# A change to a kernel

A Trainium2 kernel in Tile. Each change is traced through the code before it is run; then its result is given, and at the end why.

## The inputs

From the reference program:

~~~python
D_MODEL = 1024
BATCH = 1
SEQ = 512
DEPTH = 2
DEC_BATCH = 8
DEC_SEQ = 1
PAST_LEN = 2048
PAGE_SIZE = 128
N_A_LAYERS = DEPTH // 2
N_B_LAYERS = DEPTH - N_A_LAYERS
HEAD_DIM = 64
N_HEADS = D_MODEL // HEAD_DIM
N_KV_HEADS = 4
GROUP = N_HEADS // N_KV_HEADS
ROT_DIM = HEAD_DIM // 4
ROPE_THETA = 500000.0
WINDOW = 128
BLOCK = 128
CONV_WIDTH = 3
FFN_HIDDEN = -(-8 * D_MODEL // (3 * 256)) * 256
PLE_DIM = 256
RMS_EPS = 1e-6
NEG_INF = -1e30
kernel_name = "yoco_shortconv_swa_sink_decoder_step"
_drawn_inputs = setup_inputs
def setup_inputs(seed: int = 0) -> dict:
    key = jax.random.key(seed)
    ks = iter(jax.random.split(key, 40))
    f32 = jnp.float32
    def nrm(shape, scale):
        return jax.random.normal(next(ks), shape, f32) * scale
    w_buf = min(WINDOW, PAST_LEN)
    qw = N_HEADS * HEAD_DIM
    kvw = N_KV_HEADS * HEAD_DIM
    return {
        "x_prompt": nrm((BATCH, SEQ, D_MODEL), 1.0),
        "x_sample": nrm((DEC_BATCH, DEC_SEQ, D_MODEL), 1.0),
        "state_conv": nrm((N_A_LAYERS, DEC_BATCH, CONV_WIDTH - 1, D_MODEL), 1.0),
        "cache_k_win": nrm((DEC_BATCH, w_buf, N_KV_HEADS, HEAD_DIM), 1.0),
        "cache_v_win": nrm((DEC_BATCH, w_buf, N_KV_HEADS, HEAD_DIM), 1.0),
        "p_prompt": nrm((DEPTH, BATCH, SEQ, PLE_DIM), 1.0),
        "p_sample": nrm((DEPTH, DEC_BATCH, DEC_SEQ, PLE_DIM), 1.0),
        "norm_mix_g": 1.0 + nrm((DEPTH, D_MODEL), 0.02),
        "norm_ffn_g": 1.0 + nrm((DEPTH, D_MODEL), 0.02),
        "norm_ple_g": 1.0 + nrm((DEPTH, D_MODEL), 0.02),
        "kv_norm_g": 1.0 + nrm((D_MODEL,), 0.02),
        "final_norm_g": 1.0 + nrm((D_MODEL,), 0.02),
        "conv_w_in": nrm((N_A_LAYERS, D_MODEL, 3 * D_MODEL), D_MODEL ** -0.5),
        "conv_w": nrm((N_A_LAYERS, CONV_WIDTH, D_MODEL), CONV_WIDTH ** -0.5),
        "conv_w_out": nrm((N_A_LAYERS, D_MODEL, D_MODEL), D_MODEL ** -0.5),
        "w_k": nrm((D_MODEL, kvw), D_MODEL ** -0.5),
        "w_v": nrm((D_MODEL, kvw), D_MODEL ** -0.5),
        "w_q": nrm((N_B_LAYERS, D_MODEL, qw), D_MODEL ** -0.5),
        "sinks": nrm((N_B_LAYERS, N_HEADS), 0.5),
        "w_o": nrm((N_B_LAYERS, qw, D_MODEL), qw ** -0.5),
        "ffn_w_gate": nrm((DEPTH, D_MODEL, FFN_HIDDEN), D_MODEL ** -0.5),
        "ffn_w_up": nrm((DEPTH, D_MODEL, FFN_HIDDEN), D_MODEL ** -0.5),
        "ffn_w_down": nrm((DEPTH, FFN_HIDDEN, D_MODEL), FFN_HIDDEN ** -0.5),
        "ple_w_proj": nrm((DEPTH, PLE_DIM, D_MODEL), PLE_DIM ** -0.5),
        "ple_w_gate": nrm((DEPTH, D_MODEL, D_MODEL), D_MODEL ** -0.5),
    }
def setup_inputs(seed=0):
    import zlib
    import numpy as np
    out = dict(_drawn_inputs(seed))
    spreads = {}
    factors = {'norm_ffn_g': 3.933,
     'norm_ple_g': 64.0,
     'kv_norm_g': 8.374,
     'final_norm_g': 7.779,
     'sinks': 24.807}
    for name, (base, spread) in spreads.items():
        noise = np.random.default_rng([zlib.crc32(name.encode()), seed]).standard_normal(out[name].shape)
        drawn = base * np.exp(spread * noise) if base else spread * noise
        out[name] = __import__('jax').numpy.asarray(drawn.astype(out[name].dtype))
    for name, factor in factors.items():
        out[name] = (out[name] * factor).astype(out[name].dtype)
    return out
~~~

## The kernel

This version passes the check below. Lines that stand in the diff are not repeated here, as marked.

~~~python
from contextlib import ExitStack
import numpy as np
import concourse.bacc as bacc
import concourse.bass as bass
import concourse.tile as tile
from concourse import mybir
from concourse.bass_utils import run_bass_kernel_spmd
F32 = mybir.dt.float32
F32R = mybir.dt.float32r
I32 = mybir.dt.int32
AF = mybir.ActivationFunctionType
ALU = mybir.AluOpType
AX = mybir.AxisListType
D = 1024
S = 512
NB = 8
T = S + NB
TH = T // 2
KD = D // 128
FF = 2816
MF = FF // 128
PLE = 256
KP = PLE // 128
HD = 64
NH = 16
NKV = 4
GR = NH // NKV
WIN = 128
PAST = 2048
ROT = 16
THETA = 500000.0
EPS = 1e-6
NEG = -1e30
N_MIX0, N_FFN0, N_PLE0, N_KV, N_MIX1, N_FFN1, N_PLE1, N_FIN = range(8)
def _program(nc, a, o):
    with tile.TileContext(nc) as tc, ExitStack() as ctx:
        cp = ctx.enter_context(tc.tile_pool(name="const", bufs=1))
        ap = ctx.enter_context(tc.tile_pool(name="acts", bufs=1))
        tp = ctx.enter_context(tc.tile_pool(name="temps", bufs=6))
# ... lines 40 to 47 stand in the diff
            G.dma_start(t, a[name])
# ... lines 49 to 72 stand in the diff
            return g8[:, k:k + 1] if n == N_MIX1 else gains[:, n, k:k + 1]
        def slot(tag, shape, dt, name):
            return ap.tile(shape, dt, tag=tag, name=name)
# ... lines 76 to 82 stand in the diff
                tag = DTAGS[i]
                i += 1
                w = 1 if tag[0] == "E" else 2
                t = slot(tag, [128, w, 2, T], F32R, f"{name}{tag}")
                out += [(t[:, q, 0, :], t[:, q, 1, :]) for q in range(w)]
            return out[:n]
        def split_to(pair, src):
            A.copy(pair[0], src)
            V.tensor_tensor(pair[1], src, pair[0].bitcast(F32), ALU.subtract)
# ... lines 92 to 151 stand in the diff
        def after(m, norm, nids, pairs):
            norm.add(m)
            for nid, pr in zip(nids, pairs):
# ... lines 155 to 171 stand in the diff
            w = [convw[:, q, j:j + 1] for q in range(3)]
            c = temp(f"c{j}")
            A.mul(c, u, w[2])
            V.scalar_tensor_tensor(c[:, 1:S], u[:, 0:S - 1], w[1], c[:, 1:S], ALU.mult, ALU.add)
            V.scalar_tensor_tensor(c[:, 2:S], u[:, 0:S - 2], w[0], c[:, 2:S], ALU.mult, ALU.add)
            V.scalar_tensor_tensor(c[:, S:], cstate[:, j, 1, :], w[1], c[:, S:], ALU.mult, ALU.add)
            V.scalar_tensor_tensor(c[:, S:], cstate[:, j, 0, :], w[0], c[:, S:], ALU.mult, ALU.add)
            G.tensor_copy(cs[:, j, :2 + NB], u[:, S - 2:])
            V.tensor_tensor(c, c, r, ALU.mult)
            pb = dense(a["w_in"][3 * j + 2], cx, f"pb{j}")
# ... lines 182 to 293 stand in the diff
                V.tensor_tensor_reduce(P[:, j, :w], ps[:, j, :w], mask[:, 256 - w:], 1.0, -3e38,
                                       ALU.add, ALU.max, mxs[:, j:j + 1])
            sk = sinkb[:, 8 * p + 4 * e:8 * p + 4 * e + 4]
            V.tensor_tensor(mxs, mxs, sk, ALU.max)
            nmx = sp.tile([128, 4], F32, tag="nmx", name=f"nmx{nm_}")
            V.tensor_scalar(nmx, mxs, -1.0, None, ALU.mult)
            es = sp.tile([128, 4], F32, tag="es", name=f"es{nm_}")
            V.tensor_tensor(es, sk, mxs, ALU.subtract)
            A.activation(es, es, AF.Exp)
            sm = sp.tile([128, 4], F32, tag="sm", name=f"sm{nm_}")
# ... lines 304 to 342 stand in the diff
            G.tensor_copy(ks[:, p, :, WIN], ksm[:, p, :])
        vc = slot("DP", [128, NB, 256], F32, "vc")
        nc.sync.dma_start(vc, a["vc"])
# ... lines 346 to 353 stand in the diff
            for j in range(4):
                for e in range(2):
                    rows = slice(e * HD, (e + 1) * HD)
                    c0 = 8 * p + 4 * e + j
                    G.tensor_copy(qe[rows, c0:c0 + 7 * 144 + 1:144], qsm[rows, 4 * p + j, :])
            for b in range(NB):
                TE.matmul(psx[:, :WIN + 1], qe[:, b * 128:(b + 1) * 128], ks[:, p, b, :WIN + 1],
                          start=(p == 0 and b == 0), stop=(p == 1 and b == NB - 1))
        mxs = sp.tile([128, 1], F32, tag="smx", name="smx")
        V.tensor_reduce(mxs, psx[:, :WIN + 1], AX.X, ALU.max)
        V.tensor_tensor(mxs, mxs, sinkr, ALU.max)
        nmx = sp.tile([128, 1], F32, tag="snm", name="snm")
        V.tensor_scalar(nmx, mxs, -1.0, None, ALU.mult)
# ... lines 367 to 385 stand in the diff
                          pts[:, b * 16 + 8 * p:b * 16 + 8 * p + 8], start=True, stop=True)
            nw = pts[:, 128:256].rearrange("p (b c) -> p b c", b=NB)[:, :, 8 * p:8 * p + 8]
            V.tensor_tensor(sov[:, p], nw, vsm[:, p, :].unsqueeze(2).broadcast_to([128, NB, 8]), ALU.mult)
        V.tensor_tensor(sov, sov, pso, ALU.add)
        for p, (oh, ol) in enumerate((o0, o1)):
            for e in range(2):
                rows = slice(e * HD, (e + 1) * HD)
# ... lines 393 to 399 stand in the diff
        fx = [xpair(k, f"fx1{k}") for k in range(KD)]
        nf = Norm("f1")
# ... lines 402 to 413 stand in the diff
    "kw": (128, 2, WIN + NB),
    "vw": (128, 2, WIN + NB),
    "kc": (128, 2, NB, WIN),
    "vc": (WIN - 1, NB, 256),
}
def _wtiles(w):
    kin, kout = w.shape[-2:]
    w = w.reshape(w.shape[:-2] + (kin // 128, 128, kout // 128, 128))
    n = w.ndim - 4
    return w.transpose(tuple(range(n)) + (n + 2, n + 1, n, n + 3))
def _fmajor(x):
    t, f = x.shape
    return x.reshape(t, f // 128, 128).transpose(2, 1, 0)
def _tables():
    half = ROT // 2
    inv = np.power(np.float64(THETA), -np.arange(half, dtype=np.float64) / half).astype(np.float32)
    pos = np.concatenate([np.arange(S), np.full(NB, PAST)]).astype(np.float32)
    ang = (pos[:, None] * inv[None, :]).astype(np.float64)
    cos, sin = np.cos(ang).astype(np.float32).T, np.sin(ang).astype(np.float32).T
    c = np.ones((128, T), np.float32)
    s = np.zeros((128, T), np.float32)
    for b in (0, HD):
        c[b:b + half], c[b + half:b + ROT] = cos, cos
        s[b:b + half], s[b + half:b + ROT] = -sin, sin
    q = np.arange(WIN)[:, None]
    k = np.arange(2 * WIN)[None, :]
    ok = (q + WIN - k >= 0) & (q + WIN - k <= WIN)
    return c, s, np.where(ok, 0.0, NEG).astype(np.float32)
def _layout(i):
    i = {k: np.asarray(v) for k, v in i.items()}
    r = {}
    r["xT"] = _fmajor(np.concatenate([i["x_prompt"][0], i["x_sample"][:, 0]], 0))
    r["pT"] = np.stack([_fmajor(np.concatenate([i["p_prompt"][l, 0], i["p_sample"][l, :, 0]], 0)) for l in range(2)])
    w_in = i["conv_w_in"][0].reshape(D, 3, KD, 128)[:, [1, 2, 0]]
    r["w_in"] = _wtiles(w_in.transpose(0, 2, 1, 3).reshape(D, 3 * D))
    r["w_out"] = _wtiles(i["conv_w_out"][0])
    r["w_gate"] = _wtiles(i["ffn_w_gate"])
    r["w_up"] = _wtiles(i["ffn_w_up"])
    r["w_down"] = _wtiles(i["ffn_w_down"])
    r["w_pgate"] = _wtiles(i["ple_w_gate"])
    r["w_proj"] = _wtiles(i["ple_w_proj"])
    r["w_k"] = _wtiles(i["w_k"])
    r["w_v"] = _wtiles(i["w_v"])
    wq = i["w_q"][0].reshape(D, 2, 2, GR, HD).transpose(0, 1, 3, 2, 4).reshape(D, D)
    r["w_q"] = _wtiles(wq)
    wo = i["w_o"][0].reshape(2, 2, GR, HD, D).transpose(0, 2, 1, 3, 4).reshape(D, D)
    r["w_o"] = _wtiles(wo)
    g = np.stack([i["norm_mix_g"][0], i["norm_ffn_g"][0], i["norm_ple_g"][0], i["kv_norm_g"],
                  i["norm_mix_g"][1], i["norm_ffn_g"][1], i["norm_ple_g"][1], i["final_norm_g"]])
    r["gains"] = g.reshape(8, KD, 128).transpose(2, 0, 1)
    r["convw"] = i["conv_w"][0].reshape(3, KD, 128).transpose(2, 0, 1)
    r["cstate"] = i["state_conv"][0].reshape(NB, 2, KD, 128).transpose(3, 2, 1, 0)
    r["kc"] = i["cache_k_win"].reshape(NB, WIN, 2, 128).transpose(3, 2, 0, 1)
    r["vc"] = i["cache_v_win"].reshape(NB, WIN, 256).transpose(1, 0, 2)
    r["sinkb"] = np.broadcast_to(i["sinks"][0], (128, NH))
    r["sinkr"] = np.tile(i["sinks"][0], NB).reshape(128, 1)
    r["ident"] = np.eye(128, dtype=np.float32)
    r["tabc"], r["tabs"], r["mask"] = _tables()
    return {k: np.ascontiguousarray(v) for k, v in r.items()}
def kernel(**inputs):
    arrays = _layout(inputs)
    nc = bacc.Bacc("TRN2", target_bir_lowering=False, num_devices=1)
    a = {k: nc.dram_tensor(f"in_{k}", v.shape, mybir.dt.from_np(v.dtype), kind="ExternalInput").ap()
         for k, v in arrays.items()}
    o = {k: nc.dram_tensor(f"out_{k}", s, F32, kind="ExternalOutput").ap() for k, s in _OUTS.items()}
    _program(nc, a, o)
    res = run_bass_kernel_spmd(nc, [{f"in_{k}": v for k, v in arrays.items()}], core_ids=[0]).results[0]
    res = {k: np.asarray(res[f"out_{k}"]) for k in _OUTS}
    y = res["y"].transpose(2, 1, 0).reshape(T, D)
    cs = res["cs"].transpose(2, 1, 0).reshape(2 + 2 * NB, D)
    kw = res["kw"].transpose(2, 1, 0).reshape(WIN + NB, NKV, HD)
    vw = res["vw"].transpose(2, 1, 0).reshape(WIN + NB, NKV, HD)
    ksw = res["kc"].transpose(2, 3, 1, 0).reshape(NB, WIN, NKV, HD)
    vsw = np.concatenate([res["vc"].transpose(1, 0, 2).reshape(NB, WIN - 1, NKV, HD), vw[WIN:][:, None]], 1)
    c = np.ascontiguousarray
    return (c(y[:S][None]), c(y[S:][:, None]), c(cs[:2][None, None]),
            c(np.stack([cs[2 + NB:], cs[2:2 + NB]], 1)[None]),
            c(kw[:WIN][None]), c(vw[:WIN][None]), c(ksw), c(vsw))
~~~

## The check

Each version is built for the chip and then run in the instruction-level simulator with its race detector on. The run must end, and the outputs must be finite and agree with the reference within bounds. A version can fail by a data race, a semaphore race, a deadlock, NaN or inf, wrong values, a read of memory that it has not written, or a refusal by the build. The simulator fills memory that was never written with NaN and refuses most reads of bytes that still belong to an earlier tile. Tile gives a tile its slot at its first write; tiles of one tag take their slots in the order in which the code first writes them, while other ready work may be reordered; a deadlock over slots is found when the kernel is built. The race detector takes semaphore waits and drains, with what follows from them, as order. Queue order serves between TensorE's matmuls and transposes, except in the row-tile case below; on another engine it does not order a compute instruction's write after an earlier compute instruction's read, whatever the distance. It also counts as data races, when nothing orders them, two engines on one PSUM bank and 32-partition quadrant, reads included; two matmuls from different row tiles of one tiling mode into one bank and quadrant; and two Pool instructions in which different Q7 cores both read or both write the same 16 partitions, the cores being counted from each operand's start partition. A wait on an engine's compute instruction covers its earlier compute instructions. Most reads of SBUF or PSUM bytes last written under another tensor's name are refused, padding included.

## Change 1, to the kernel above

~~~diff
--- before.py
+++ after.py
@@ -40,8 +40,8 @@
         sp = ctx.enter_context(tc.tile_pool(name="small", bufs=4))
         wr = ctx.enter_context(tc.tile_pool(name="wraw", bufs=3))
         wp = ctx.enter_context(tc.tile_pool(name="wpair", bufs=4))
-        pp = ctx.enter_context(tc.tile_pool(name="ps2", bufs=3, space=bass.MemoryType.PSUM))
-        pq = ctx.enter_context(tc.tile_pool(name="ps1", bufs=2, space=bass.MemoryType.PSUM))
+        pp = ctx.enter_context(tc.tile_pool(name="ps2", bufs=1, space=bass.MemoryType.PSUM))
+        pq = ctx.enter_context(tc.tile_pool(name="ps1", bufs=1, space=bass.MemoryType.PSUM))
         V, A, G, TE = nc.vector, nc.scalar, nc.gpsimd, nc.tensor
         def const(name, shape):
             t = cp.tile(shape, F32, tag=name, name=name)
@@ -49,24 +49,20 @@
             return t
         def temp(name, dt=F32, shape=None):
             return tp.tile(shape or [128, T], dt, tag="t", name=name)
+        banks = {"tags": "ABC", "i": 0}
         def ps2(name):
-            return pp.tile([128, 2, 512], F32, tag="ps2", name=name)
+            tags = banks["tags"]
+            banks["i"] += 1
+            return pp.tile([128, 2, 512], F32, tag=tags[banks["i"] % len(tags)], name=name)
+        def ps1(name, shape=None):
+            return pq.tile(shape or [128, 512], F32, tag="b", bufs=1, name=name)
         def halves(t):
             return t.rearrange("p (a c) -> p a c", a=2)
+        gains = const("gains", [128, 8, KD])
         h = [cp.tile([128, T], F32, tag=f"h{k}", name=f"h{k}") for k in range(KD)]
-        for k in range(KD):
-            (nc.sync if k % 2 == 0 else A).dma_start(h[k], a["xT"][:, k, :])
-        gains = const("gains", [128, 8, KD])
-        ones = cp.tile([128, 128], F32, tag="ones", name="ones")
+        nc.sync.dma_start(h[0], a["xT"][:, 0, :])
+        ones = cp.tile([128, 1], F32, tag="ones", name="ones")
         G.memset(ones, 1.0 / D)
-        convw = const("convw", [128, 3, KD])
-        cstate = const("cstate", [128, KD, 2, NB])
-        ident = const("ident", [128, 128])
-        tabc = const("tabc", [128, T])
-        tabs = const("tabs", [128, T])
-        mask = const("mask", [128, 2 * WIN])
-        sinkb = const("sinkb", [128, NH])
-        sinkr = const("sinkr", [128, 1])
         g8 = cp.tile([128, KD], F32, tag="g8", name="g8")
         V.tensor_scalar(g8, gains[:, N_MIX1, :], HD ** -0.5, None, ALU.mult)
         def gain(n, k):
@@ -76,7 +72,7 @@
         def xpair(i, name):
             t = slot(f"X{i}", [128, 2, T], F32R, name)
             return t[:, 0, :], t[:, 1, :]
-        DTAGS = ["D0", "D1", "E0", "E1"] + [f"D{i}" for i in range(3, 11)]
+        DTAGS = ["E2", "E3", "E4", "E5", "E0", "E1"] + [f"D{i}" for i in range(3, 11)]
         def dpairs(n, first, name):
             out, i = [], first
             while len(out) < n:
@@ -92,60 +88,89 @@
         def prep(pair, n, k):
             A.mul(pair[0], h[k], gain(n, k))
             V.scalar_tensor_tensor(pair[1], h[k], gain(n, k), pair[0].bitcast(F32), ALU.mult, ALU.subtract)
-        def wsplit(w, name):
+        def wsplit(w, name, step=8, dst=None):
             kt = w.shape[1]
             res = []
-            for k0 in range(0, kt, 8):
-                n = min(8, kt - k0)
+            for k0 in range(0, kt, step):
+                n = min(step, kt - k0)
                 raw = wr.tile([128, 8, 128], F32, tag="raw", name=f"{name}r{k0}")
                 nc.sync.dma_start(raw[:, :n], w[:, k0:k0 + n, :])
                 for q0 in range(0, n, 4):
                     q = min(4, n - q0)
-                    pr = wp.tile([128, 2, 4, 128], F32R, tag="pair", name=f"{name}p{k0 + q0}")
+                    if dst is None:
+                        pr = wp.tile([128, 2, 4, 128], F32R, tag="pair", name=f"{name}p{k0 + q0}")
+                    else:
+                        pr = dst[:, :, k0 + q0:k0 + q0 + q]
                     A.copy(pr[:, 0, :q], raw[:, q0:q0 + q])
                     V.tensor_tensor(pr[:, 1, :q], raw[:, q0:q0 + q], pr[:, 0, :q].bitcast(F32), ALU.subtract)
                     res += [(pr[:, 0, i, :], pr[:, 1, i, :]) for i in range(q)]
             return res
-        def dense(w, xs, name):
+        def dense(w, xs, name, mid=None, ws=None):
             ps = ps2(name)
-            ws = wsplit(w, name)
+            ws = ws or wsplit(w, name)
             n = len(ws)
             for k in range(n):
+                if mid and k == 5:
+                    mid()
                 (wh, wl), (xh, xl) = ws[k], xs[k]
                 for i, (l, r) in enumerate(((wh, xh), (wh, xl), (wl, xh))):
                     for c in range(2):
                         TE.matmul(ps[:, c, :TH], l, r[:, c * TH:(c + 1) * TH],
                                   start=(k == 0 and i == 0), stop=(k == n - 1 and i == 2))
             return ps[:, :, :TH]
+        def products(ps, ws, xs, cols, mid=None):
+            n = len(ws)
+            for k in range(n):
+                if mid and k == 5:
+                    mid()
+                (wh, wl), (xh, xl) = ws[k], xs[k]
+                for i, (l, r) in enumerate(((wh, xh), (wh, xl), (wl, xh))):
+                    TE.matmul(ps, l, r[:, cols], start=(k == 0 and i == 0), stop=(k == n - 1 and i == 2))
         class Norm:
-            def __init__(self, name):
-                self.name = name
+            def __init__(self, name, cols=slice(0, T)):
+                self.name, self.cols, self.n = name, cols, 0
+                self.w = cols.stop - cols.start
                 self.acc = cp.tile([128, T], F32, tag="acc", name=f"acc{name}")
-                self.n = 0
             def add(self, k):
+                x, acc = h[k][:, self.cols], self.acc[:, :self.w]
                 if self.n == 0:
-                    A.activation(self.acc, h[k], AF.Square)
+                    A.activation(acc, x, AF.Square)
                 else:
-                    sq = temp(f"sq{self.name}{k}")
-                    A.activation(sq, h[k], AF.Square)
-                    V.tensor_tensor(self.acc, self.acc, sq, ALU.add)
+                    sq = temp(f"sq{self.name}{k}")[:, :self.w]
+                    A.activation(sq, x, AF.Square)
+                    V.tensor_tensor(acc, acc, sq, ALU.add)
                 self.n += 1
             def finish(self):
-                ms = ps2(f"ms{self.name}")
-                for c in range(2):
-                    TE.matmul(ms[:, c, :TH], ones, self.acc[:, c * TH:(c + 1) * TH], start=True, stop=True)
-                x = temp(f"x{self.name}")
-                V.tensor_scalar(halves(x), ms[:, :, :TH], EPS, None, ALU.add)
-                yi = temp(f"yi{self.name}", I32)
+                nm_, w = self.name, self.w
+                q = 104 if w == T else 52
+                nq = w // q
+                ms = ps1(f"ms{nm_}", [128, 16])
+                for c in range(nq):
+                    TE.matmul(ms[:q, c:c + 1], self.acc[:, c * q:(c + 1) * q], ones, start=True, stop=True)
+                x, yi, y, e = (sp.tile([128, 8], d, tag=f"n{i}", bufs=1, name=f"n{i}{nm_}")[:q, :nq]
+                               for i, d in enumerate((F32, I32, F32, F32)))
+                V.tensor_scalar(x, ms[:q, :nq], EPS, None, ALU.add)
                 V.tensor_scalar(yi, x.bitcast(I32), 1, None, ALU.logical_shift_right)
-                y = cp.tile([128, T], F32, tag="r", bufs=2, name=f"r{self.name}")
                 V.tensor_scalar(y.bitcast(I32), yi, -1.0, 1597463007.0, ALU.mult, ALU.add)
-                e = temp(f"e{self.name}")
                 for _ in range(3):
                     V.scalar_tensor_tensor(e, y, -0.5, y, ALU.mult, ALU.mult)
                     V.tensor_tensor(e, e, x, ALU.mult)
                     V.scalar_tensor_tensor(y, e, 1.5, y, ALU.add, ALU.mult)
-                return y
+                yr = sp.tile([128, 2, 8], F32R, tag="nr", bufs=1, name=f"nr{nm_}")
+                V.tensor_copy(yr[:q, 0, :nq], y)
+                V.tensor_tensor(yr[:q, 1, :nq], y, yr[:q, 0, :nq].bitcast(F32), ALU.subtract)
+                r = self.r = cp.tile([128, T], F32, tag="r", name=f"r{nm_}")
+                n0 = min(nq, 4)
+                for lo, hi, tag in ((0, n0, "o"), (n0, nq, "b")):
+                    if lo == hi:
+                        continue
+                    ps = pq.tile([128, 512], F32, tag=tag, name=f"rb{nm_}{lo}")
+                    for c in range(lo, hi):
+                        for i in range(2):
+                            TE.matmul(ps[:, (c - lo) * q:(c - lo + 1) * q],
+                                      yr[:q, i, c:c + 1].broadcast_to([q, 128]), identr[:q, :q],
+                                      start=(i == 0), stop=(i == 1))
+                    A.copy(r[:, lo * q:hi * q], ps[:, :(hi - lo) * q])
         def resid(m, ps, norm, nid, pair):
             V.tensor_tensor(halves(h[m]), halves(h[m]), ps, ALU.add)
             after(m, norm, nid, pair)
@@ -155,17 +180,34 @@
                 prep(pr[m], nid, m)
         cx = [xpair(k, f"cx{k}") for k in range(KD)]
         nm = Norm("c")
+        prep(cx[0], N_MIX0, 0)
+        w00 = wsplit(a["w_in"][0], "w00", 4)
+        for k in range(1, KD):
+            nc.sync.dma_start(h[k], a["xT"][:, k, :])
+        for k in range(1, KD):
+            prep(cx[k], N_MIX0, k)
+        ident = const("ident", [128, 128])
+        identr = cp.tile([128, 128], F32R, tag="identr", name="identr")
+        A.copy(identr, ident)
+        convw = const("convw", [128, 3, KD])
+        cstate = const("cstate", [128, KD, 2, NB])
+        tabc = const("tabc", [128, T])
+        tabs = const("tabs", [128, T])
+        mask = const("mask", [128, 2 * WIN])
+        sinkb = const("sinkb", [128, NH])
+        sinkr = const("sinkr", [128, 1])
         for k in range(KD):
-            after(k, nm, (N_MIX0,), (cx,))
-        r = nm.finish()
-        r2 = temp("r2")
-        V.tensor_tensor(r2, r, r, ALU.mult)
+            nm.add(k)
         cs = cp.tile([128, KD, 2 + 2 * NB], F32, tag="cs", name="cs")
         G.tensor_copy(cs[:, :, 2 + NB:], cstate[:, :, 1, :])
         yx = dpairs(KD, 0, "y")
         for j in range(KD):
-            pc = dense(a["w_in"][3 * j], cx, f"pc{j}")
-            px_ = dense(a["w_in"][3 * j + 1], cx, f"px{j}")
+            pc = dense(a["w_in"][3 * j], cx, f"pc{j}", ws=w00 if j == 0 else None)
+            px_ = dense(a["w_in"][3 * j + 1], cx, f"px{j}", nm.finish if j == 0 else None)
+            if j == 0:
+                r = nm.r
+                r2 = cp.tile([128, T], F32, tag="r2", name="r2")
+                V.tensor_tensor(r2, r, r, ALU.mult)
             u = temp(f"u{j}")
             V.tensor_tensor(halves(u), px_, halves(r2), ALU.mult)
             V.tensor_tensor(halves(u), pc, halves(u), ALU.mult)
@@ -182,112 +224,116 @@
             V.tensor_tensor(halves(c), pb, halves(c), ALU.mult)
             split_to(yx[j], c)
         nc.sync.dma_start(o["cs"], cs)
-        def ffn_ple(i, fx, nf, nids_next, pairs_next, norm_next):
-            r = nf.finish()
+        def ffn(i, fx, nf):
             dp = slot("DP", [128, KP, 2, T], F32R, f"p{i}")
             pe = [(dp[:, q, 0, :], dp[:, q, 1, :]) for q in range(KP)]
+            hid = dpairs(MF, 0, f"hid{i}")
+            for m in range(MF):
+                pg = dense(a["w_gate"][i, m], fx, f"g{i}{m}", nf.finish if m == 0 else None)
+                t = temp(f"tg{i}{m}")
+                V.tensor_tensor(halves(t), pg, halves(nf.r), ALU.mult)
+                A.activation(t, t, AF.Silu)
+                pu = dense(a["w_up"][i, m], fx, f"u{i}{m}")
+                u = temp(f"tu{i}{m}")
+                V.tensor_tensor(halves(u), pu, halves(nf.r), ALU.mult)
+                V.tensor_tensor(u, t, u, ALU.mult)
+                split_to(hid[m], u)
             for q in range(KP):
                 pt = temp(f"pt{i}{q}")
                 nc.sync.dma_start(pt, a["pT"][i, :, q, :])
                 split_to(pe[q], pt)
-            hid = dpairs(MF, 0, f"hid{i}")
-            for m in range(MF):
-                pg = dense(a["w_gate"][i, m], fx, f"g{i}{m}")
-                t = temp(f"tg{i}{m}")
-                V.tensor_tensor(halves(t), pg, halves(r), ALU.mult)
-                A.activation(t, t, AF.Silu)
-                pu = dense(a["w_up"][i, m], fx, f"u{i}{m}")
-                u = temp(f"tu{i}{m}")
-                V.tensor_tensor(halves(u), pu, halves(r), ALU.mult)
-                V.tensor_tensor(u, t, u, ALU.mult)
-                split_to(hid[m], u)
             px = [xpair(k, f"px{i}{k}") for k in range(KD)]
             nq = Norm(f"q{i}")
             for m in range(KD):
                 pd = dense(a["w_down"][i, m], hid, f"d{i}{m}")
                 resid(m, pd, nq, ((N_PLE0, N_PLE1)[i],), (px,))
-            r = nq.finish()
-            pairs = pairs_next()
-            nn = Norm(norm_next)
-            for m in range(KD):
-                pg = dense(a["w_pgate"][i, m], px, f"pg{i}{m}")
-                t = temp(f"tq{i}{m}")
-                V.tensor_tensor(halves(t), pg, halves(r), ALU.mult)
-                A.activation(t, t, AF.Sigmoid)
-                pj = dense(a["w_proj"][i, m], pe, f"pj{i}{m}")
-                V.tensor_tensor(halves(t), pj, halves(t), ALU.mult)
-                V.tensor_tensor(h[m], h[m], t, ALU.add)
-                after(m, nn, nids_next, pairs)
-            return pairs, nn
+            return px, pe, nq
         fx = [xpair(k, f"fx0{k}") for k in range(KD)]
         nf = Norm("f0")
         for m in range(KD):
             po = dense(a["w_out"][m], yx, f"po{m}")
             resid(m, po, nf, (N_FFN0,), (fx,))
-        (kx, mx), nk = ffn_ple(0, fx, nf, (N_KV, N_MIX1),
-                               lambda: (dpairs(KD, 0, "kx"), dpairs(KD, 5, "mx")), "k")
-        r = nk.finish()
+        px, pe, nq = ffn(0, fx, nf)
+        kx, mx = dpairs(KD, 0, "kx"), dpairs(KD, 7, "mx")
+        nk = Norm("k")
+        for m in range(KD):
+            pg = dense(a["w_pgate"][0, m], px, f"pg0{m}", nq.finish if m == 0 else None)
+            t = temp(f"tq0{m}")
+            V.tensor_tensor(halves(t), pg, halves(nq.r), ALU.mult)
+            A.activation(t, t, AF.Sigmoid)
+            pj = dense(a["w_proj"][0, m], pe, f"pj0{m}")
+            V.tensor_tensor(halves(t), pj, halves(t), ALU.mult)
+            V.tensor_tensor(h[m], h[m], t, ALU.add)
+            after(m, nk, (N_KV, N_MIX1), (kx, mx))
         dp = slot("DP", [128, 2, T], F32, "rope")
         cr, sr = dp[:, 0, :], dp[:, 1, :]
-        V.tensor_tensor(cr, tabc, r, ALU.mult)
-        V.tensor_tensor(sr, tabs, r, ALU.mult)
         shuf = list(range(8, 16)) + list(range(0, 8)) + list(range(16, 32))
         ksm = cp.tile([128, 2, NB], F32, tag="ksm", name="ksm")
         vsm = cp.tile([128, 2, NB], F32, tag="vsm", name="vsm")
         qsm = cp.tile([128, 8, NB], F32, tag="qsm", name="qsm")
-        def rope(ps, name):
+        def rope(ps, name, t=None):
             q = temp(f"{name}a")
             V.stream_shuffle(halves(q), ps, shuf)
             V.tensor_tensor(q, q, sr, ALU.mult)
-            t = temp(f"{name}b")
+            t = temp(f"{name}b") if t is None else t
             V.tensor_tensor(halves(t), ps, halves(cr), ALU.mult)
             V.tensor_tensor(t, t, q, ALU.add)
             return t
-        kk = dpairs(2, 9, "kk")
+        def dup(dst, src, e):
+            nc.sync.dma_start(dst[(1 - e) * HD:(2 - e) * HD].bitcast(F32), src[e * HD:(e + 1) * HD].bitcast(F32))
+        def ksplit(p, tag, t):
+            kt = slot(tag, [128, 2, 2, T], F32R, f"kk{p}")
+            for e in range(2):
+                rows = slice(e * HD, (e + 1) * HD)
+                A.copy(kt[rows, e, 0], t[rows])
+                V.tensor_tensor(kt[rows, e, 1], t[rows], kt[rows, e, 0].bitcast(F32), ALU.subtract)
+                dup(kt[:, e], kt[:, e], e)
+            return kt
+        kt32 = []
         for p in range(2):
-            t = rope(dense(a["w_k"][p], kx, f"k{p}"), f"k{p}")
+            pk = dense(a["w_k"][p], kx, f"k{p}", nk.finish if p == 0 else None)
+            if p == 0:
+                r = nk.r
+                V.tensor_tensor(cr, tabc, r, ALU.mult)
+                V.tensor_tensor(sr, tabs, r, ALU.mult)
+            t = rope(pk, f"k{p}", cp.tile([128, T], F32, tag="k32", name="k32") if p else None)
             nc.sync.dma_start(o["kw"][:, p, :], t[:, S - WIN:])
             G.tensor_copy(ksm[:, p, :], t[:, S:])
-            split_to(kk[p], t)
-        vt = []
+            kt32.append(t)
+        vv = slot("D9", [128, 2, 2, 4, 128], F32R, "vv")
         for p in range(2):
             pv = dense(a["w_v"][p], kx, f"v{p}")
-            t = cp.tile([128, T], F32, tag="vt", bufs=2, name=f"vt{p}")
+            t = temp(f"vt{p}")
             V.tensor_tensor(halves(t), pv, halves(r), ALU.mult)
             nc.sync.dma_start(o["vw"][:, p, :], t[:, S - WIN:])
             G.tensor_copy(vsm[:, p, :], t[:, S:])
-            vt.append(t)
-        def vpad(p, tag):
-            t = slot(tag, [128, 2, 4, 2, 128], F32R, f"vp{p}")
-            G.memset(t[:, :, :, 0, HD:].bitcast(F32), 0.0)
-            G.memset(t[:, :, :, 1, :HD].bitcast(F32), 0.0)
-            ps = pq.tile([128, 4, 128], F32, tag="ps1", name=f"vps{p}")
+            ps = ps1(f"vps{p}", [128, 4, 128])
             for n in range(4):
-                TE.transpose(ps[:, n, :], vt[p][:, n * 128:(n + 1) * 128], ident)
-            for e in range(2):
-                c = slice(e * HD, (e + 1) * HD)
-                A.copy(t[:, 0, :, e, c], ps[:, :, c])
-                V.tensor_tensor(t[:, 1, :, e, c], ps[:, :, c], t[:, 0, :, e, c].bitcast(F32), ALU.subtract)
-            return t
+                TE.transpose(ps[:, n, :], t[:, n * 128:(n + 1) * 128], ident)
+            A.copy(vv[:, p, 0], ps)
+            V.tensor_tensor(vv[:, p, 1], ps, vv[:, p, 0].bitcast(F32), ALU.subtract)
+        kk0 = ksplit(0, "D8", kt32[0])
         qx = [None] * 8
         def qtile(t_):
-            qx[t_] = xpair(t_, f"q{t_}")
+            qx[t_] = q2 = slot(f"X{t_}", [128, 2, T], F32R, f"q{t_}")
             t = rope(dense(a["w_q"][t_], mx, f"q{t_}"), f"q{t_}")
             G.tensor_copy(qsm[:, t_, :], t[:, S:])
-            split_to(qx[t_], t)
-        def unit(p, n, e, vp, pv):
-            rows = slice(e * HD, (e + 1) * HD)
+            lo = temp(f"qlo{t_}", F32R)
+            for e in range(2):
+                rows = slice(e * HD, (e + 1) * HD)
+                A.copy(q2[rows, e], t[rows])
+                V.tensor_tensor(lo[rows], t[rows], q2[rows, e].bitcast(F32), ALU.subtract)
+                dup(q2[:, e], lo, e)
+        def unit(p, n, e, kt, po, rc):
             nk_ = 1 if n == 0 else 2
             kc = slice(max(n - 1, 0) * 128, (n + 1) * 128)
             w = nk_ * 128
             nm_ = f"{p}{n}{e}"
-            ps = pp.tile([128, 4, 256], F32, tag="ps2", name=f"s{nm_}")
+            ps = pp.tile([128, 4, 256], F32, tag="C", name=f"s{nm_}")
             for j in range(4):
-                qh, ql = qx[4 * p + j]
-                kh, kl = kk[p]
-                for i, (l, r_) in enumerate(((qh, kh), (qh, kl), (ql, kh))):
-                    TE.matmul(ps[:, j, :w], l[rows, n * 128:(n + 1) * 128], r_[rows, kc],
-                              start=(i == 0), stop=(i == 2))
+                for i in range(2):
+                    TE.matmul(ps[:, j, :w], qx[4 * p + j][:, e, n * 128:(n + 1) * 128], kt[:, e, i, kc],
+                              start=(i == 0), stop=(i == 1))
             P = slot(f"E{e}", [128, 4, 256], F32, f"P{nm_}")
             mxs = sp.tile([128, 4], F32, tag="mxs", name=f"mxs{nm_}")
             for j in range(4):
@@ -304,39 +350,46 @@
             for j in range(4):
                 A.activation(P[:, j, :w], P[:, j, :w], AF.Exp, bias=nmx[:, j:j + 1], accum_out=sm[:, j:j + 1])
             V.tensor_tensor(sm, sm, es, ALU.add)
-            V.reciprocal(sm, sm)
+            V.reciprocal(rc[:, :, e], sm)
+            PT = [slot(f"E{2 + 2 * e + i}", [128, 2, 512], F32R, f"PT{nm_}{i}") for i in range(2)]
+            for c in range(nk_):
+                pt = ps1(f"pt{nm_}{c}")
+                for j in range(4):
+                    TE.transpose(pt[:, j * 128:(j + 1) * 128], P[:, j, c * 128:(c + 1) * 128], ident)
+                A.copy(PT[0][:, c], pt)
+                V.tensor_tensor(PT[1][:, c], pt, PT[0][:, c].bitcast(F32), ALU.subtract)
             for j in range(4):
-                V.tensor_scalar(P[:, j, :w], P[:, j, :w], sm[:, j:j + 1], None, ALU.mult)
-            pt = ps2(f"pt{nm_}")
-            for c in range(nk_):
+                for c in range(nk_):
+                    b = n - nk_ + 1 + c
+                    for i, (x, y) in enumerate(((0, 0), (0, 1), (1, 0))):
+                        TE.matmul(po[:, j, e], PT[x][:, c, j * 128:(j + 1) * 128],
+                                  vv[:, p, y, b, e * HD:(e + 1) * HD],
+                                  start=(c == 0 and i == 0), stop=(c == nk_ - 1 and i == 2))
+        def attn(p, kt, oh, ol):
+            for n in range(4):
+                po = pq.tile([128, 4, 2, HD], F32, tag="o", bufs=1, name=f"po{p}{n}")
+                rc = sp.tile([128, 4, 2], F32, tag="rc", name=f"rc{p}{n}")
+                for e in range(2):
+                    unit(p, n, e, kt, po, rc)
+                on = cp.tile([128, 4, 2, HD], F32, tag="on", name=f"on{p}{n}")
+                V.tensor_tensor(on.rearrange("p j e d -> p (j e) d"), po.rearrange("p j e d -> p (j e) d"),
+                                rc.rearrange("p j e -> p (j e)").unsqueeze(2).broadcast_to([128, 8, HD]), ALU.mult)
+                ot = ps1(f"ot{p}{n}", [128, 4, 128])
                 for j in range(4):
-                    TE.transpose(pt[:, c, j * 128:(j + 1) * 128], P[:, j, c * 128:(c + 1) * 128], ident)
-            PT = slot(f"D{e}", [128, 2, 2, 512], F32R, f"PT{nm_}")
-            A.copy(PT[:, 0, :nk_], pt[:, :nk_])
-            V.tensor_tensor(PT[:, 1, :nk_], pt[:, :nk_], PT[:, 0, :nk_].bitcast(F32), ALU.subtract)
-            for c in range(nk_):
-                b = n - nk_ + 1 + c
-                for i, (x, y) in enumerate(((0, 0), (0, 1), (1, 0))):
-                    TE.matmul(pv, vp[:, x, b, e, :], PT[:, y, c, :],
-                              start=(e == 0 and c == 0 and i == 0), stop=(e == 1 and c == nk_ - 1 and i == 2))
-        def attn(p, vp, oh, ol):
-            for n in range(4):
-                pv = pq.tile([128, 512], F32, tag="ps1", name=f"pv{p}{n}")
-                for e in range(2):
-                    unit(p, n, e, vp, pv)
-                pv4 = pv.rearrange("p (j c) -> p j c", j=4)
+                    TE.transpose(ot[:, j], on[:, j].rearrange("p e d -> p (e d)"), ident)
                 c = slice(n * 128, (n + 1) * 128)
-                A.copy(oh[:, :, c], pv4)
-                V.tensor_tensor(ol[:, :, c], pv4, oh[:, :, c].bitcast(F32), ALU.subtract)
+                A.copy(oh[:, :, c], ot)
+                V.tensor_tensor(ol[:, :, c], ot, oh[:, :, c].bitcast(F32), ALU.subtract)
         def otiles(p, th, tl):
             return slot(th, [128, 4, T], F32R, f"oh{p}"), slot(tl, [128, 4, T], F32R, f"ol{p}")
         for t_ in range(4):
             qtile(t_)
-        vp0 = vpad(0, "D9")
+        banks["tags"] = "AB"
         o0 = otiles(0, "D3", "D10")
-        attn(0, vp0, *o0)
+        attn(0, kk0, *o0)
         for t_ in range(4, 8):
             qtile(t_)
+        kk1 = ksplit(1, "D4", kt32[1])
         ks = slot("D7", [128, 2, NB, WIN + 2], F32, "ks")
         for p in range(2):
             nc.sync.dma_start(ks[:, p, :, :WIN], a["kc"][:, p, :, :])
@@ -346,8 +399,7 @@
         nc.sync.dma_start(o["kc"], ks[:, :, :, 1:WIN + 1])
         nc.sync.dma_start(o["vc"], vc[1:])
         o1 = otiles(1, "D5", "D6")
-        vp1 = vpad(1, "D4")
-        psx = pq.tile([128, 512], F32, tag="ps1", name="psx")
+        psx = ps1("psx")
         for p in range(2):
             qe = slot(f"X{p}", [128, NB * 128], F32, f"qe{p}")
             G.memset(qe, 0.0)
@@ -367,19 +419,18 @@
         es = sp.tile([128, 1], F32, tag="ses", name="ses")
         A.activation(es, sinkr, AF.Exp, bias=nmx)
         sm = sp.tile([128, 1], F32, tag="ssm", name="ssm")
-        P = temp("sP")
+        P = slot("X2", [128, T], F32, "sP")
         A.activation(P[:, :WIN + 1], psx[:, :WIN + 1], AF.Exp, bias=nmx, accum_out=sm)
         V.tensor_tensor(sm, sm, es, ALU.add)
         V.reciprocal(sm, sm)
         V.tensor_scalar(P[:, :WIN + 1], P[:, :WIN + 1], sm, None, ALU.mult)
-        pst = pq.tile([128, 512], F32, tag="ps1", name="pst")
+        pst = ps1("pst")
         TE.transpose(pst[:, :128], P[:, :128], ident)
         TE.matmul(pst[:, 128:256], P[:, WIN:WIN + 1].broadcast_to([128, 128]), ident, start=True, stop=True)
-        pts = temp("sPT")
+        pts = slot("X3", [128, 2, T], F32, "sPT")[:, 0, :]
         V.tensor_copy(pts[:, :256], pst[:, :256])
-        pso = pq.tile([128, 2, NB, 8], F32, tag="ps1", name="pso")
-        so = temp("so")
-        sov = so[:, :2 * NB * 8].rearrange("p (g b c) -> p g b c", g=2, b=NB)
+        pso = ps1("pso", [128, 2, NB, 8])
+        sov = cp.tile([128, 2, NB, 8], F32, tag="so", name="so")
         for p in range(2):
             for b in range(NB):
                 TE.matmul(pso[:, p, b, :], vc[:, b, p * 128:(p + 1) * 128],
@@ -393,7 +444,7 @@
                 src = sov[rows, p, :, 4 * e:4 * e + 4].rearrange("p b j -> p j b")
                 A.copy(oh[rows, :, S:], src)
                 V.tensor_tensor(ol[rows, :, S:], src, oh[rows, :, S:].bitcast(F32), ALU.subtract)
-        attn(1, vp1, *o1)
+        attn(1, kk1, *o1)
         for m in range(KD):
             po = dense(a["w_o"][m, :, 0:4], [(o0[0][:, j], o0[1][:, j]) for j in range(4)], f"o0{m}")
             V.tensor_tensor(halves(h[m]), halves(h[m]), po, ALU.add)
@@ -402,12 +453,37 @@
         for m in range(KD):
             po = dense(a["w_o"][m, :, 4:8], [(o1[0][:, j], o1[1][:, j]) for j in range(4)], f"o1{m}")
             resid(m, po, nf, (N_FFN1,), (fx,))
-        _, ny = ffn_ple(1, fx, nf, (), lambda: (), "y")
-        r = ny.finish()
-        for k in range(KD):
-            t = temp(f"y{k}")
-            V.scalar_tensor_tensor(t, h[k], gain(N_FIN, k), r, ALU.mult, ALU.mult)
-            nc.sync.dma_start(o["y"][:, k, :], t)
+        banks["tags"] = "ABC"
+        px, pe, nq = ffn(1, fx, nf)
+        wg = []
+        for m in range(KD):
+            t = slot(f"D{3 + m}", [128, 2, KD, 128], F32R, f"wg{m}")
+            wg.append([(t[:, 0, k], t[:, 1, k]) for k in range(KD)])
+            wsplit(a["w_pgate"][1, m], f"wg{m}", dst=t)
+        wj = []
+        for m in range(0, KD, 2):
+            t = slot(f"E{m // 2}", [128, 2, 2, KP, 128], F32R, f"wj{m}")
+            for q in range(2):
+                wsplit(a["w_proj"][1, m + q], f"wj{m + q}", dst=t[:, q])
+                wj.append([(t[:, q, 0, k], t[:, q, 1, k]) for k in range(KP)])
+        for cols in (slice(0, 312), slice(312, T)):
+            w = cols.stop - cols.start
+            ny = Norm(f"y{w}", cols)
+            for m in range(KD):
+                ps = ps2(f"pg1{m}{w}")
+                products(ps[:, 0, :w], wg[m], px, cols, nq.finish if m == 0 and cols.start == 0 else None)
+                t = temp(f"tq1{m}{w}")[:, :w]
+                V.tensor_tensor(t, ps[:, 0, :w], nq.r[:, cols], ALU.mult)
+                A.activation(t, t, AF.Sigmoid)
+                products(ps[:, 1, :w], wj[m], pe, cols)
+                V.tensor_tensor(t, ps[:, 1, :w], t, ALU.mult)
+                V.tensor_tensor(h[m][:, cols], h[m][:, cols], t, ALU.add)
+                ny.add(m)
+            ny.finish()
+            for k in range(KD):
+                t = temp(f"y{k}{w}")[:, :w]
+                V.scalar_tensor_tensor(t, h[k][:, cols], gain(N_FIN, k), ny.r[:, :w], ALU.mult, ALU.mult)
+                nc.sync.dma_start(o["y"][:, k, cols], t)
 _OUTS = {
     "y": (128, KD, T),
     "cs": (128, KD, 2 + 2 * NB),
~~~

### Trace

1. Hunks in order.
- Pools: `ps2` goes to bufs=1 with tags A, B, C; `ps1` goes to bufs=1 with tags "b" and "o".
- Constants: `gains` loads first, `ones` becomes [128,1], and the other constants load later.
- DTAGS: D0 and D1 become E2..E5.
- `wsplit`/`dense`: arguments `step`, `dst`, `mid`, `ws` are added, and so is `products`.
- `Norm`: column ranges; a [q, nq] Newton step; a broadcast by matmul through `identr`; tag "r" falls from bufs=2 to the pool's one slot.
- Conv: `w00`, and `nm.finish` as `mid`; `r2` moves to the const pool.
- `ffn_ple` is split into `ffn` and inline code.
- K, V, Q: `ksplit`, `vv`, `dup` DMAs; scores now have K=128.
- Attention: P is transposed, output goes to tag "o", normalisation comes later.
- Decode: `sP`, `sPT`, `so` leave the temps pool.
- Tail: `wg` and `wj` stay resident, and two column passes each end in a norm and output.

2. PSUM space. Each `[128, 2, 512]` F32 tile is 4 KiB, two banks. Tags A, B, C take six banks, "b" and "o" one each: eight of eight. It fits.

3. SBUF space, bytes per partition.
- Slots: X 8×4160 = 33280, D 8×8320 = 66560, E 6×4160 = 24960, DP 8320.
- Others: h 16640, temps 12480, wraw 12288, wpair 16384. Sum so far 190912.
- Const: acc, r, r2, k32 8320; on 2048; so 512; tables 4160; mask 1024; ident and identr 1024; cs 576; cstate 512; gains 256; convw 96; sinkb 64; ones, sinkr, g8 40; ksm, vsm, qsm 384. Sum 19016.
- Small pool: about 640, or about 1.4 KiB with padding.
- The total is near 211.4 thousand, against about 212992 usable by the Trainium skill's SBUF page. Tight, but it fits.

4. Does the new `finish` compute the right numbers? For w=520, q=104 and nq=5; `ms[:q, c:c+1]` gets acc-columns times 1/D. `yr` holds a high and a low part. `broadcast_to([q, 128])` as stationary against `identr[:q, :q]` puts yr[n] on all 128 rows. Four chunks fill 416 columns of "o", the fifth 104 of "b". Each `start` clears the bank's bits, not the data (the skill's PSUM page), and the chunk groups run one after another, so finished chunks survive. For w=312: q=52, nq=6; for 208: nq=4, and `lo == hi` skips the second part. Values hold.

5. Is `identr` written before use? `A.copy(identr, ident)` precedes `nm.finish`, which runs at k == 5 of `px_` for j=0. Each dense given a `mid` has n=8, so each `finish` runs.

6. Conv start. `ws=w00` holds two of the four wpair slots; `pc` uses them and they free. The PSUM counter starts at 1: pc B, px C, pb A. `pc` waits for r2, which comes from `nm.finish` through "b" and "o". Nothing there waits for `pc`, so no cycle.

7. Slots in the middle. DTAGS gives 6 + 16 = 22 = MF pairs. `kx` takes the six E slots and D3; `mx` starts at index 7, D4..D7. D8 holds kk0, D9 vv, D3/D10 o0, D4 kk1 after the last qtile, D5/D6 o1, D7 ks. E0/E1 hold P and E2..E5 hold PT, after `kx` is finished. `vv` is 8192 bytes in a slot of 8320. These fit.

8. Scores. `q2` rows of head e hold the high part and the other 64 rows the low part by `dup`; `kt[:, e]` has both halves equal. Two matmuls with kh and kl give (qh+ql)(kh+kl). Right. In `unit`, two heads' `po` groups share one bank but run in sequence, each on its own columns, so no group's bits are cleared while it is open.

9. Now tag "r". It is `self.r = cp.tile([128, T], F32, tag="r", name=f"r{nm_}")` in the pool `bufs=1`: one slot. Conv's r is last read in the conv loop before f0's is first written; f0's before q0's; q0's before k's; k's in V and the tables before f1's; f1's before q1's. All of these close, because the last reader is earlier in the code than the next first write.

10. The tail is different. `nq.finish if m == 0 and cols.start == 0` fills rq1 once, in the first pass. Both passes read it: `V.tensor_tensor(t, ps[:, 0, :w], nq.r[:, cols], ALU.mult)`. Between the passes stands `ny.finish()` of the first pass, which first writes ry312, also tag "r". Question: can ry312 get the slot?

11. rq1 is released only after all its accessors, and these include the eight reads with cols 312..520. So `A.copy(r[:, lo * q:hi * q], ...)` of ry312 has to wait for second-pass multiplies.

12. Can the scheduler pull the second pass forward to save this? Those multiplies write `temp(f"tq1{m}{w}")`, tag "t", six slots. In code order the tag's first writes are the eight y{k}312, then tq10208. The y{k}312 tiles are written by `V.scalar_tensor_tensor(t, h[k][:, cols], gain(N_FIN, k), ny.r[:, :w], ...)`, which reads ry312. First writes of one tag keep code order, so tq10208 comes after y0312.

13. The cycle: ry312 waits for the release of rq1; that waits for the tq1·208 multiplies; their "t" tiles come after y0312; y0312 needs ry312. No choice of ready work breaks it. A second slot for "r" is what would have been needed here; the earlier version's `bufs=2` was dropped from this tag.

14. Remaining places. `wg` in D3..D10 and `wj` in E0..E3 are written after hid and the o tiles are last read, and hold 8192 and 4096 bytes in slots of 8320 and 4160. `products` writes ps halves 0 and 1 in different banks, width 312 or 208. `acc` for y208 follows y312's `ms` matmuls, which do not depend on r. None fails before the slot cycle, and no new operand stands out as illegal for its engine: GpSimd touches no PSUM, and DVE instructions with a PSUM input have only one.

15. Weighing: the "r" slot cycle in the two-pass tail is certain on every schedule, and slot deadlocks are found at build. The forecast is that the build reports a deadlock before any value is computed.

Verdict before the run: it deadlocks (chance of passing: 3 in 100).

### Result

The version deadlocked.

~~~text
DeadlockException: Deadlock detected!
Tile ry312_14185 (needed by I-14195, InstTensorCopy from kernel.py::173) is waiting for a slot of tag 'r' of pool 'const' (bufs=1); all of that tag's slots are held by rq1_13850.
Tile pg13208_14342 (needed by I-14343, InstMatmult from kernel.py::128) is waiting for a slot of tag 'A' of pool 'ps2' (bufs=1); all of that tag's slots are held by pg10208_14227.
Tile pg14208_14381 (needed by I-14382, InstMatmult from kernel.py::128) is waiting for a slot of tag 'B' of pool 'ps2' (bufs=1); all of that tag's slots are held by pg11208_14264.
Tile pg15208_14420 (needed by I-14421, InstMatmult from kernel.py::128) is waiting for a slot of tag 'C' of pool 'ps2' (bufs=1); all of that tag's slots are held by pg12208_14303.
If the tiles on a line above must be live at the same time, raise bufs= for their tag or give some of them another tag.
  line 555, in kernel: _program(nc, a, o)
  line 36, in _program: with tile.TileContext(nc) as tc, ExitStack() as ctx:
~~~

## Trying a fix

Step 13 found this cycle. In the message, ry312_14185 is the one tile waiting for tag 'r', held by rq1_13850; the A, B and C lines for pg13208, pg14208 and pg15208 are its backlog. Tag "r2", idle after the conv loop, supplies storage without new bytes.

~~~diff
--- before.py
+++ after.py
@@ -160,5 +160,5 @@
                 V.tensor_copy(yr[:q, 0, :nq], y)
                 V.tensor_tensor(yr[:q, 1, :nq], y, yr[:q, 0, :nq].bitcast(F32), ALU.subtract)
-                r = self.r = cp.tile([128, T], F32, tag="r", name=f"r{nm_}")
+                r = self.r = cp.tile([128, T], F32, tag="r" if w == T else "r2", name=f"r{nm_}")
                 n0 = min(nq, 4)
                 for lo, hi, tag in ((0, n0, "o"), (n0, nq, "b")):
~~~

Only the two tail norms have w below T, so ry312 and ry208 now share "r2", whose conv readers are long finished, while rq1 keeps "r" through both passes. The y312 outputs read ry312 before ry208 is first written, so no new cycle appears. Both tags hold 2080 bytes, so the space total is unchanged. The remaining risk is a fault in values or ordering that the deadlock hid. Chance of passing: 86 in 100.

The patched version passed the check.

The patched version passed, so the cycle on "r" is gone, no later slot fault was behind it, and the space fits; nothing was run on a chip. The patch cures the fault for the check: rq1 stays live while ry312 lies under "r2". It adds no bytes and takes back no part of the change. ry208 still waits for the last reads of ry312, as under any one-slot tag.

## Why change 1 failed

First writes under one tag keep code order, and a tile's slot frees only after its last reader. The second-pass readers of rq1 write tiles of tag "t" that come after y0312, and y0312 reads ry312, so the one slot of "r" can never pass from rq1 to ry312. Lying later in the code would not by itself hold those readers back, since other ready work may be reordered; the order of tag "t" does. Before the change, `ffn_ple` multiplied every column by r before `ny.finish()`, and the tag had `bufs=2`.

On a chip. The build stops while the instructions are being ordered, so no program exists and nothing reaches a chip.

The trace in hindsight. The forecast of a deadlock was right, and steps 9 to 13 decided it.

Step 13 says "A second slot for "r" is what would have been needed here". That is too narrow: the patched version keeps one slot for "r" and passes with another tag. By step 3's own total, near 211.4 thousand against about 212992, a second slot of 2080 bytes would likely not have fitted.

To carry over. When a loop is split into passes, look for a tile that a later pass still reads while an earlier pass needs its slot for a new tile. Either those reads can run before the new tile is first written, whatever the order of the other tags they write, or one of the two tiles needs another slot or tag.
